# A change to a kernel

A Trainium2 kernel in Tile. Each change is traced through the code before it is run; then its result is given, and at the end why.

## The inputs

From the reference program:

~~~python
D_MODEL = 1024
BATCH = 1
SEQ = 512
DEPTH = 1
ROPE_THETA = 500000.0
POS_OFFSET_MAX = 4096
MLA_HEADS = 8
MLA_NOPE = 64
MLA_ROPE = 32
MLA_V = 64
Q_LORA = 256
KV_LORA = 128
ATTN_QBLOCK = 128
MOBA_HEADS = 8
MOBA_HD = 64
MOBA_ROT = MOBA_HD // 4
MOBA_BLOCK = 256
MOBA_TOPK = 3
MOBA_QCHUNK = 128
MIX_WIDTH = MLA_HEADS * MLA_V + MOBA_HEADS * MOBA_HD
IN_COLS = Q_LORA + KV_LORA + MLA_ROPE + 3 * MOBA_HEADS * MOBA_HD
N_EXPERTS = 32
MOE_TOPK = 4
D_FF = 1024
SWIGLU_LIMIT = 7.0
SWIGLU_ALPHA = 1.702
MOE_BLOCK = 128
DN_ALPHA = (2.0 * DEPTH) ** 0.25
DN_BETA = (8.0 * DEPTH) ** -0.25
kernel_name = 'hymba_mla_moba_gptoss_deepnorm'
~~~

The reference program's inputs, by name, type and shape:

~~~text
x: float32 [1, 512, 1024]
positions: int32 [1, 512]
w_in: float32 [1, 1024, 1952]
q_a_norm: float32 [1, 256]
w_q_b: float32 [1, 256, 768]
kv_a_norm: float32 [1, 128]
w_kv_b: float32 [1, 128, 1024]
w_o: float32 [1, 1024, 1024]
ln1_g: float32 [1, 1024]
ln1_b: float32 [1, 1024]
w_router: float32 [1, 1024, 32]
b_router: float32 [1, 32]
w_gate: float32 [1, 32, 1024, 1024]
b_gate: float32 [1, 32, 1024]
w_up: float32 [1, 32, 1024, 1024]
b_up: float32 [1, 32, 1024]
w_down: float32 [1, 32, 1024, 1024]
b_down: float32 [1, 32, 1024]
ln2_g: float32 [1, 1024]
ln2_b: float32 [1, 1024]
~~~

## The kernel

This version passes the check below. Parts that the changes do not touch are left out, as marked.

~~~python
import math
from contextlib import ExitStack
import numpy as np
import concourse.bass as bass
import concourse.tile as tile
from concourse import mybir
from concourse._compat import with_exitstack
F32 = mybir.dt.float32
F32R = mybir.dt.float32r
BF16 = mybir.dt.bfloat16
I32 = mybir.dt.int32
AF = mybir.ActivationFunctionType
ALU = mybir.AluOpType
AX = mybir.AxisListType
PSUM = bass.MemoryType.PSUM
DRAM = bass.MemoryType.DRAM
P = 128
T = 512
NT = T // P
D = 1024
KD = D // P
E = 32
FF = 1024
DN_ALPHA = 2.0 ** 0.25
NLARGE = 16
NFIX = 2
NEG = -1.0e30
NBMAX = 64
RANK_OF_STEP = [0, 1]
# ... lines 30 to 32 left out
LARGE = [r < NLARGE for r in RANK_OF_STEP]
_C = {}
def _const_array():
    cols = []
    def put(name, a):
        a = np.asarray(a, np.float32)
        off = sum(c.shape[1] for c in cols)
        _C[name] = (off, a.shape[1])
        cols.append(a)
    p = np.arange(P)
    put("ident", np.eye(P))
    put("iota", np.tile(np.arange(T)[None, :], (P, 1)))
    ia = (500000.0 ** (-np.arange(0, 32, 2) / 32.0)).astype(np.float32)
    ib = (500000.0 ** (-np.arange(0, 16, 2) / 16.0)).astype(np.float32)
    put("invrow", np.tile(np.concatenate([ia, ib])[None, :], (P, 1)))
# ... lines 48 to 55 left out
    put("keyrow", np.tile(key[None, :], (P, 1)))
# ... lines 57 to 64 left out
    put("seqrow", np.tile(seq[None, :], (P, 1)))
    put("iodup", np.tile(np.concatenate([np.arange(64)] * 2 + [np.arange(64, 96)] * 4)[None, :], (P, 1)))
    put("j64", np.tile((64.0 * np.arange(8))[None, :], (P, 1)))
    return np.ascontiguousarray(np.concatenate(cols, 1))
CONST = _const_array()
def _const_bf16():
    import ml_dtypes
    p = np.arange(P)
    a = np.concatenate([np.eye(P), np.where(p[None, :] <= p[:, None], 0.0, NEG), p[:, None] < p[None, :],
                        np.ones((P, P))], 1)
    return np.ascontiguousarray(a.astype(ml_dtypes.bfloat16))
CONSTB = _const_bf16()
@with_exitstack
def kernel_body(ctx: ExitStack, tc: tile.TileContext, a: dict, out: bass.AP, dbg=None):
    nc = tc.nc
    dbg = dbg or {}
    V, S, G, PE = nc.vector, nc.scalar, nc.gpsimd, nc.tensor
    cp = ctx.enter_context(tc.tile_pool(name="cp", bufs=1))
    ring = ctx.enter_context(tc.tile_pool(name="ring", bufs=8))
    dr = ctx.enter_context(tc.tile_pool(name="dr", bufs=1, space=DRAM))
    def rtile(name, dt=F32):
        return ring.tile([P, 4096], dt, tag="ring", name=name)
    NW = CONST.shape[1]
    x1d = dr.tile([T, D], F32, name="x1d")
    hxh, hxl = rtile("hxh", F32R), rtile("hxl", F32R)
    hq, hk, hwk, hpt, hwv, hat = (rtile(n) for n in ("hq", "hk", "hwk", "hpt", "hwv", "hat"))
    def k8(ap):
        return ap.rearrange("p (k t) -> p k t", k=KD)
# ... lines 93 to 100 left out
    cst = cp.tile([P, NW], F32, name="cst")
    def C(name):
        o, n = _C[name]
        return cst[:, o:o + n]
    post = cp.tile([P, NT], I32, name="post")
    gT = cp.tile([P, 3], F32, name="gT")
    cstb = cp.tile([P, 4, P], BF16, name="cstb")
    identb, cmaskb, ustrb, onesb = (cstb[:, i, :] for i in range(4))
    epst = cp.tile([P, 3], F32, name="epst")
    dumm = epst[:, 2:3]
    tokc = cp.tile([P, NT - 1, 3], BF16, name="tokc")
# ... lines 112 to 129 left out
    pp = ctx.enter_context(tc.tile_pool(name="pp", bufs=8, space=PSUM))
    def bank(name):
        return pp.tile([P, 512], F32, tag="b", name=name)
    pE = tc.alloc_tile_pool(name="pE", bufs=1, side="right")
    qkT = pE.tile([P, 8, T], F32, name="qkT")
    vmo = pE.tile([P, NT, 512], F32, name="vmo")
    pB = tc.alloc_tile_pool(name="pB", bufs=1)
    def wsplit(src, n, name):
        h = pB.tile([P, 512], F32R, tag="wh", name="h" + name, bufs=3)
        l = pB.tile([P, 512], F32R, tag="wl", name="l" + name, bufs=3)
        S.copy(h[:, 0:n], src)
        V.tensor_tensor(l[:, 0:n], src, h[:, 0:n].bitcast(F32), ALU.subtract)
        return h, l
    def proj_k(ps, k, h, l, n, ts_=range(NT)):
        for t in ts_:
            o = ps[t][:, 0:n]
            tt = slice(t * P, (t + 1) * P)
            PE.matmul(o, xh[:, k, tt], h[:, 0:n], start=(k == 0), stop=False)
            PE.matmul(o, xh[:, k, tt], l[:, 0:n], start=False, stop=False)
            PE.matmul(o, xl[:, k, tt], h[:, 0:n], start=False, stop=(k == KD - 1))
    INV2PI = 1.0 / (2.0 * math.pi)
    MAGIC = 12582912.0
    C1 = 6.28125
    C2 = 2.0 * math.pi - C1
    def sincos(ang, nbuf, sn, cn):
        for dst, sh, off in ((sn, 0.0, 0.0), (cn, 0.25, math.pi / 2)):
            V.tensor_scalar(nbuf, ang, INV2PI, sh, ALU.mult, ALU.add)
            V.tensor_scalar(nbuf, nbuf, MAGIC, None, ALU.add)
            V.tensor_scalar(nbuf, nbuf, MAGIC, None, ALU.subtract)
            yield
            V.scalar_tensor_tensor(dst, nbuf, -C1, ang, ALU.mult, ALU.add)
            V.scalar_tensor_tensor(dst, nbuf, -C2, dst, ALU.mult, ALU.add)
            if off:
                V.tensor_scalar(dst, dst, off, None, ALU.add)
            V.tensor_scalar(dst, dst, 3.1415925, -3.1415925, ALU.min, ALU.max)
            yield
            sins.append(dst)
    cs = pB.tile([P, 2, NT, 24], F32, name="cs")
    posf = pB.tile([P, NT], F32, name="posf")
    ang = pB.tile([P, NT, 24], F32, name="ang")
    nb0 = pB.tile([P, NT, 24], F32, name="nb0")
    sins = []
    def trig():
        V.tensor_copy(posf, post)
        V.tensor_tensor(ang, posf.unsqueeze(2).to_broadcast([P, NT, 24]),
                        C("invrow").unsqueeze(1).to_broadcast([P, NT, 24]), ALU.mult)
        yield from sincos(ang, nb0, cs[:, 1], cs[:, 0])
        V.tensor_scalar(angT, posb_i, C("invT"), None, ALU.mult)
        yield from sincos(angT, nbT, sinT, cosT)
    angT = hk[:, 512:1024]
    nbT = hk[:, 1024:1536]
    sinT = pB.tile([P, T], F32, name="sinT")
    cosT = pB.tile([P, T], F32, name="cosT")
# ... lines 183 to 192 left out
    class Proj:
        def __init__(self):
            self.pend = []
            self.spl = {}
            self.left = 3 * KD * 2
            self.steps = self.gen()
        def adv(self, n=1):
            for _ in range(n):
                next(self.steps, None)
        def split(self, g):
            if g >= 3 * KD or g in self.spl:
                return
            if g == 2 * KD:
                assert prep_done[0]
                nc.sync.dma_start(wV, a["wB"][2])
            w = (wQ, wK, wV)[g // KD]
            self.spl[g] = wsplit(w[:, g % KD, :], 512, f"s{g}")
        def gen(self):
            for ci in range(3):
                ps = [bank(f"pj{ci}{t}") for t in range(NT)]
                for k in range(KD):
# ... lines 214 to 218 left out
                    self.split(g + 1)
                    yield
                    proj_k(ps, k, h, l, 512, (2, 3))
                    self.left -= 1
# ... lines 223 to 225 left out
                    if k < KD - 1:
                        yield
                for t in range(NT):
                    self.evac(ci, t, ps[t])
                if ci:
                    nc.sync.dma_start(wo[ci - 1], a["w_o"][:, 4096 * (ci - 1):4096 * ci])
                yield
        def evac(self, ci, t, ps):
            if ci == 2:
                S.copy(vmo[:, t, :], ps)
                return
            tok = pB.tile([P, 512], F32, tag="tok", name=f"tok{ci}_{t}", bufs=4)
            S.activation(tok, ps, AF.Copy, scale=0.125 if ci == 0 else 1.0)
            tv = tok.rearrange("p (h d) -> p h d", h=8)
            u = pB.tile([P, 8, 2, 8], F32, tag="ropu", name=f"ru{ci}_{t}")
            w_ = pB.tile([P, 8, 2, 8], F32, tag="ropw", name=f"rw{ci}_{t}")
# ... lines 242 to 249 left out
            def tr():
                pt = bank(f"ptok{ci}_{t}")
                for j in range(4):
                    PE.transpose(pt[:, j * P:(j + 1) * P], tok[:, j * P:(j + 1) * P], ident)
                V.tensor_copy(qkT[:, ci * 4:ci * 4 + 4, t * P:(t + 1) * P],
                              pt.rearrange("p (j q) -> p j q", j=4))
            self.pend.append(tr)
    pj = Proj()
    lat = pB.tile([P, NT, 416], F32, name="lat")
    latT = pB.tile([P, 3, T], F32, name="latT")
    junk = pB.tile([P, 256], BF16, name="junk")
    ss = pB.tile([P, 2, NT], F32, name="ss")
    kro = pB.tile([P, NT, 4, 32], F32, name="kro")
    krt = pB.tile([P, 4, NT, 16], F32, name="krt")
    SC_A = 1.0 / math.sqrt(96.0)
    def squares(*ts_):
        for t in ts_:
            S.activation(junk[:, 0:256], pjA[t][:, 0:256], AF.Square, accum_out=ss[:, 0, t:t + 1])
            S.activation(junk[:, 0:128], pjA[t][:, 256:384], AF.Square, accum_out=ss[:, 1, t:t + 1])
# ... lines 269 to 280 left out
    squares(2, 3)
    S.activation(ss[:, 0, :], ss[:, 0, :], AF.Sqrt, scale=1.0 / 256, bias=epst[:, 0:1])
    S.activation(ss[:, 1, :], ss[:, 1, :], AF.Sqrt, scale=1.0 / 128, bias=epst[:, 0:1])
    for t in range(NT):
        S.copy(lat[:, t, 384:416], pjA[t][:, 384:416])
# ... lines 286 to 320 left out
            S.copy(kmT[0:64, h + 1, :], ps[64:128])
        ps = bank(f"pqm{h}")
        for k in range(2):
            PE.matmul(ps, wqv[:, k, h, :], latT[:, k, :], start=(k == 0), stop=(k == 1))
        S.copy(qmT[0:64, h, :], ps[0:64])
        qrt = hpt[:, 512 * (h % 4):512 * (h % 4) + 512]
        V.tensor_tensor(qmT[64:96, h, :], ps[64:96], cosT[64:96], ALU.mult)
        V.tensor_tensor(qrt[64:96], ps[96:128], sinT[96:128], ALU.mult)
        G.tensor_tensor(qmT[64:96, h, :], qmT[64:96, h, :], qrt[64:96], ALU.add)
        pj.adv(1)
    while pj.left > 2 * KD * 2:
        pj.adv(1)
    pj.adv(1)
    for t in range(NT):
        ps = bank(f"pvm{t}")
        PE.matmul(ps, latT[:, 2, t * P:(t + 1) * P], wkvb[:, 512:1024], start=True, stop=True)
        S.copy(vml[:, t, :], ps)
        if t % 2:
            pj.adv(1)
    prep_done[0] = True
    class Unit:
        count = 0
        def __init__(self, pr, i, pool):
            self.pr, self.i, self.pool = pr, i, pool
            self.n = (i + 1) * P
            self.un = Unit.count
            Unit.count += 1
            self.tg = f"{pr}_{i}"
        def scores(self):
            pr, i, n, pool, tg = self.pr, self.i, self.n, self.pool, self.tg
            mla = pr < 4
            qs = slice(i * P, (i + 1) * P)
            self.sc = sc = [bank(f"sc{tg}_{s}") for s in range(2)]
            for s in range(2):
                lo = 64 * s
                if mla:
                    PE.matmul(sc[s][:, :n], qmT[0:96, 2 * pr + s, qs], kmT[0:96, 2 * pr + s, :n],
                              start=True, stop=False)
                else:
                    PE.matmul(sc[s][:, :n], qkT[lo:lo + 64, pr - 4, qs], qkT[lo:lo + 64, pr, :n],
                              start=True, stop=False)
            for s in range(2):
                PE.matmul(sc[s][:, i * P:n], identb, cmaskb, start=False, stop=True)
            nmrs = pool.tile([P, 4], F32, tag="nm", name="nm" + tg, bufs=3)
            self.nm, self.rs = nmrs[:, 0:2], nmrs[:, 2:4]
            self.pb = pb0 if self.un % 2 else pool.tile([P, 2, T], F32, tag="pb", name="pb" + tg)
            for s in range(2):
                V.tensor_reduce(self.nm[:, s:s + 1], sc[s][:, :n], AX.X, ALU.max, negate=True)
            for s in range(2):
                S.activation(self.pb[:, s, :n], sc[s][:, :n], AF.Exp, bias=self.nm[:, s:s + 1], scale=1.0,
                             accum_out=self.rs[:, s:s + 1])
        def norm(self):
            n = self.n
            V.reciprocal(self.rs, self.rs)
            for s in range(2):
                V.tensor_scalar(self.pb[:, s, :n], self.pb[:, s, :n], self.rs[:, s:s + 1], None, ALU.mult)
        def trans(self):
            n, i = self.n, self.i
            self.PT = PTb[self.un % 2]
            for s in range(2):
                pt = bank(f"pt{self.tg}_{s}")
                for j in range(i + 1):
                    PE.transpose(pt[:, j * P:(j + 1) * P], self.pb[:, s, j * P:(j + 1) * P], ident)
                if s == 0:
                    V.tensor_copy(self.PT[:, s, 0:n], pt[:, 0:n])
                else:
                    S.copy(self.PT[:, s, 0:n], pt[:, 0:n])
        def av(self):
            pr, i = self.pr, self.i
            pv = bank("av" + self.tg)
            v, hh = (vml, pr) if pr < 4 else (vmo, pr - 4)
            for j in range(i + 1):
                for s in range(2):
                    c0 = (2 * hh + s) * 64
                    PE.matmul(pv[64 * s:64 * s + 64, 0:P], v[:, j, c0:c0 + 64],
                              self.PT[:, s, j * P:(j + 1) * P], start=(j == 0), stop=(j == i))
            S.copy(attnT[:, pr, i * P:(i + 1) * P], pv[:, 0:P])
    pipe = [None, None]
    def run_units(units, fill):
        for u in units:
            p1, p2_ = pipe
            u.scores()
            if p1 is not None:
                p1.trans()
            fill(u, 0)
            if p2_ is not None:
                p2_.av()
            u.norm()
            fill(u, 1)
            pipe[:] = [u, p1]
    seqB = [(pr, i) for i in range(NT) for pr in range(4)] + [(pr, 0) for pr in range(4, 8)]
    mixps = {}
    def mix(t, k):
        if k == 0:
            mixps[t] = [bank(f"mx{t}{h}") for h in range(2)]
        ps = mixps[t]
        for h in range(2):
            hs = slice(512 * h, 512 * h + 512)
            PE.matmul(ps[h], attnT[:, k, t * P:(t + 1) * P], wo[k // 4][:, k % 4, hs], start=(k == 0),
                      stop=(k == KD - 1))
            if k == KD - 1:
                z = acc[:, t, hs]
                V.scalar_tensor_tensor(z, z, DN_ALPHA, ps[h], ALU.mult, ALU.add)
    def bfill(u, w):
        if u.pr >= 4 or u.i == 3:
            pj.adv(100)
            while pj.pend:
                pj.pend.pop(0)()
            if u.pr >= 4 and w and u.pr < 7:
                mix(0, u.pr - 4)
        else:
            pj.adv(1)
    run_units([Unit(pr, i, pB) for pr, i in seqB], bfill)
    pB.release()
    accp = ctx.enter_context(tc.tile_pool(name="accp", bufs=1))
    acc = accp.tile([P, NT, D], F32, name="acc")
    RT = accp.tile([P, NT, 5, E], BF16, name="RT")
    PG = accp.tile([P, NT, 2 * E], F32, name="PG")
    TTr = accp.tile([P, T], F32R, name="TT")
    TT = TTr.bitcast(F32)
    psel = accp.tile([96, E], BF16, name="psel")
    ordi = accp.tile([1, E], I32, name="ordi")
    nbi = accp.tile([1, 1], I32, name="nbi")
    cnt = accp.tile([P, E + 1], F32, name="cnt")
    rank = accp.tile([P, 1], F32, name="rank")
    capc = accp.tile([P, 1], F32, name="capc")
    nbc = accp.tile([P, 1], F32, name="nbc")
    b3 = accp.tile([96, 2, FF], BF16, name="b3")
    br = accp.tile([P, E], F32, name="br")
    tsn = accp.tile([P, NT, 2], F32, name="tsn")
    xgA = accp.tile([P, KD, 96], F32, name="xgA")
    v0 = accp.tile([P, 6], F32, name="v0")
    sel0 = accp.tile([96, 1], BF16, name="sel0")
    maskd = accp.tile([P, NT, 4, E], BF16, name="maskd")
    pg = accp.tile([P, NT, 4, E], F32, name="pg")
    p2 = tc.alloc_tile_pool(name="p2", bufs=1)
    lng = p2.tile([P, 2, D], F32, name="lng")
    wr = p2.tile([P, KD, E], F32, name="wr")
    bst = [acc[0:96, 2 + i, :] for i in range(2)]
    for i, nm_ in enumerate(("b_gate", "b_up")):
        for r in range(3):
            nc.sync.dma_start(bst[i][32 * r:32 * r + 32, :], a[nm_])
    def ps_gu(name):
        return bank(name)
    def ps_tr(name):
        return bank(name).rearrange("p (a b) -> p a b", a=4)
    def ps_cb(name):
        return [bank(f"{name}c{c}") for c in range(2)]
    def mat64(ps, xt, w, sel, brow, rot=0, ks=range(KD), st=True):
        for k in ks:
            for c in range(2):
                hf = c ^ rot
                PE.matmul(ps[64 * c:64 * c + 64, :], xt[:, k, 0:64], w[k // 4][:, k % 4, hf * 512:(hf + 1) * 512],
                          start=(st and k == 0), stop=(k == KD - 1 and brow is None))
        if brow is not None and ks[-1] == KD - 1:
            for c in range(2):
                PE.matmul(ps[64 * c:64 * c + 64, :], sel.to_broadcast([96, 64]), brow[:, c * 512:(c + 1) * 512],
                          start=False, stop=True)
    def mat32(o, xt, w, sel, brow, ks=range(KD)):
        for k in ks:
            for c in range(4):
                PE.matmul(o[32 * c:32 * c + 32, :], xt[:, k, 64:96], w[k // 4][:, k % 4, c * 256:(c + 1) * 256],
                          start=(k == 0), stop=False)
        if ks[-1] == KD - 1:
            for c in range(4):
                PE.matmul(o[32 * c:32 * c + 32, :], sel.to_broadcast([96, 32]), brow[:, c * 256:(c + 1) * 256],
                          start=False, stop=True)
    def load_acc(t):
        nc.sync.dma_start(acc[:, t, :], a["x"][t * P:(t + 1) * P, :])
    load_acc(0)
    nc.sync.dma_start(lng[:, 0, :], a["ln1_g"].partition_broadcast(P))
    nc.sync.dma_start(lng[:, 1, :], a["ln1_b"].partition_broadcast(P))
    nc.sync.dma_start(wr, a["w_router"])
    nc.sync.dma_start(br, a["b_router"].partition_broadcast(P))
    lnb = p2.tile([P, KD], F32, name="lnb")
    nc.sync.dma_start(lnb, a["ln1_bT"])
    load_acc(1)
    def wload(src, e, name, nchunk=1, halves=(0, 1)):
        sv = src[e].rearrange("o (p k) f -> p (o k f)", p=P)
        ts = []
        for h in halves:
            w = rtile(f"{name}{h}")
            n = 4096 // nchunk
            for c in range(nchunk):
                nc.sync.dma_start(w[:, n * c:n * c + n], sv[:, 4096 * h + n * c:4096 * h + n * c + n])
            ts.append(w.rearrange("p (k f) -> p k f", k=4))
        return ts
    e0 = bass.ds(0, 1)
    early = [wload(a["w_gate"], e0, "wg0"), wload(a["w_up"], e0, "wu0")]
    tk = C("tokid")
    G.tensor_copy(tokc[:, :, 0], tk[:, 0:NT - 1])
    G.tensor_copy(tokc[:, :, 1], tk[:, NT:2 * NT - 1])
    G.memset(tokc[:, :, 2], 1.0)
    def bias_prep(i):
        bs = bst[i]
        S.copy(b3[:, i], bs)
        G.tensor_tensor(bs[32:64], bs[32:64], b3[32:64, i], ALU.subtract)
        G.tensor_tensor(bs[64:96], bs[64:96], b3[64:96, i], ALU.subtract)
        yield
        S.copy(b3[32:64, i], bs[32:64])
        S.copy(b3[64:96, i], bs[64:96])
        G.tensor_tensor(bs[64:96], bs[64:96], b3[64:96, i], ALU.subtract)
        yield
        S.copy(b3[64:96, i], bs[64:96])
        yield
    iota = C("iota")
    oh0 = p2.tile([P, NT - 1, 64], BF16, name="oh0")
    ohx = p2.tile([P, 32], F32, name="ohx")
    sel32 = p2.tile([P, E], F32, name="sel32")
    m0 = p2.tile([P, 1], BF16, name="m0")
    p0 = v0[:, 5:6]
    x1T = qkT[:, 0:4, 0:2 * P]
    x1s, shb = {}, {}
    def router_const():
        pb_ = bank("prc")
        for k in range(KD):
            PE.matmul(pb_[:, 0:E], lnb[:, k:k + 1].to_broadcast([P, P]), wr[:, k, :], start=(k == 0),
                      stop=(k == KD - 1))
        V.tensor_tensor(br, br, pb_[:, 0:E], ALU.add)
        V.tensor_scalar(sel32, iota[:, 0:E], C("eid"), None, ALU.is_equal)
    def gen_ln(t):
        z = acc[:, t, :]
        st = p2.tile([P, 2, 6], F32, tag="lnst", name=f"lnst{t}", bufs=2)
        mv = p2.tile([P, 2], F32, tag="lnmv", name=f"lnmv{t}", bufs=2)
        nb = p2.tile([P, 1], F32, tag="lnnb", name=f"lnnb{t}", bufs=2)
        for h in range(2):
            V.bn_stats(st[:, h, :], z[:, h * 512:(h + 1) * 512])
            if t == NT - 1:
                yield
        V.bn_aggr(mv, st)
        S.activation(nb, mv[:, 1:2], AF.Sqrt, scale=1.0, bias=epst[:, 1:2])
        yield
        for h in range(2):
            hs = slice(512 * h, 512 * h + 512)
            V.scalar_tensor_tensor(z[:, hs], z[:, hs], mv[:, 0:1], lng[:, 0, hs], ALU.subtract, ALU.mult)
        V.reciprocal(nb, nb)
        yield
        for h in range(2):
            pt = bank(f"x1p{t}{h}").rearrange("p (j q) -> p j q", j=4)
            for j in range(4):
                PE.transpose(pt[:, j, :], z[:, (4 * h + j) * P:(4 * h + j + 1) * P], ident)
            S.copy(x1T[:, 2 * h:2 * h + 2, :], pt.rearrange("p (r j) q -> p r (j q)", r=2))
        x1 = x1s[t] = p2.tile([P, D], F32, tag="x1", name=f"x1_{t}")
        for h in range(2):
            hs = slice(512 * h, 512 * h + 512)
            V.scalar_tensor_tensor(x1[:, hs], z[:, hs], nb, lng[:, 1, hs], ALU.mult, ALU.add)
        nc.sync.dma_start(x1d[t * P:(t + 1) * P, :], x1)
        if "x1" in dbg:
            nc.sync.dma_start(dbg["x1"][t * P:(t + 1) * P, :], x1)
        yield
        pl = bank(f"pl{t}")
        for k in range(KD):
            c = k % 4
            PE.matmul(pl[32 * c:32 * c + 32, 0:P], wr[:, k, :], x1T[:, k // 2, k % 2 * P:k % 2 * P + P], start=(k < 4), stop=(k >= 4))
        ls = x1T[:, 0, 0:P]
        V.tensor_copy(ls, pl[:, 0:P])
        S.activation(z, x1, AF.Copy, scale=DN_ALPHA)
        yield
        sh = shb[t] = bank(f"pl2{t}")
        pl2 = sh[:, 256:256 + E]
        PE.matmul(pl2, ls, sel32, start=True, stop=True)
        lg = p2.tile([P, E], F32, tag="lg", name=f"lg{t}")
        V.scalar_tensor_tensor(lg, pl2, nb, br, ALU.mult, ALU.add)
        if "lg" in dbg:
            nc.sync.dma_start(dbg["lg"][:, t, :], lg)
        mx = p2.tile([P, 8], F32, tag="mx8", name=f"mx8{t}")
        mi = p2.tile([P, 8], mybir.dt.uint32, tag="mi8", name=f"mi8{t}")
        tv = p2.tile([P, 4], F32, tag="tv", name=f"tv{t}")
        ts, nv0 = tsn[:, t, 0:1], tsn[:, t, 1:2]
        mif = p2.tile([P, 4], F32, tag="mif", name=f"mif{t}")
        eq = p2.tile([P, 4, E], F32, tag="eq", name=f"eq{t}")
        V.max(mx, lg)
        if t == NT - 1:
            V.tensor_tensor(m0, lg[:, 0:1], mx[:, 3:4], ALU.is_ge)
            yield
            ppx0 = sh[:, 300:301]
            PE.matmul(ppx0, ustrb, m0, start=True, stop=True)
            V.scalar_tensor_tensor(p0, ppx0, 1.0, m0, ALU.add, ALU.mult)
            V.tensor_scalar(ohx, iota[:, 1:33], p0, None, ALU.is_equal)
            yield
        V.max_index(mi, mx, lg)
        V.tensor_copy(mif, mi[:, 0:4])
        V.tensor_tensor(eq, iota[:, 0:E].unsqueeze(1).to_broadcast([P, 4, E]),
                        mif.unsqueeze(2).to_broadcast([P, 4, E]), ALU.is_equal)
        V.tensor_reduce(maskd[:, t, 0, :], eq.rearrange("p k e -> p e k"), AX.X, ALU.max)
        V.tensor_scalar(nv0, mx[:, 0:1], -1.0, None, ALU.mult)
        S.activation(tv, mx[:, 0:4], AF.Exp, bias=nv0, scale=1.0, accum_out=ts)
        S.activation(pg[:, t, 1, :], lg, AF.Exp, bias=nv0, scale=1.0)
        yield
        ppx = sh[:, 320:320 + E]
        PE.matmul(ppx, ustrb, maskd[:, t, 0, :], start=True, stop=(t == 0))
        for t2 in range(t):
            PE.matmul(ppx, onesb, maskd[:, t2, 0, :], start=False, stop=(t2 == t - 1))
        V.scalar_tensor_tensor(pg[:, t, 3, :], ppx, 1.0, maskd[:, t, 0, :], ALU.add, ALU.mult)
        if t < NT - 1:
            V.tensor_scalar(oh0[:, t, :], iota[:, 1:65], pg[:, t, 3, 0:1], None, ALU.is_equal)
        if t == NT - 2:
            yield
        V.tensor_scalar(pg[:, t, 3, :], pg[:, t, 3, :], -1.0, None, ALU.add)
        pos0, va, vb = pg[:, t, 3, 0:1], v0[:, 2:3], v0[:, 3:4]
        if t < NT - 1:
            V.tensor_scalar(va, pos0, 64.0, 32.0, ALU.is_ge, ALU.mult)
            V.tensor_tensor(pos0, pos0, va, ALU.add)
        else:
            V.tensor_scalar(va, p0, 33.0, v0[:, 1:2], ALU.is_ge, ALU.mult)
            V.tensor_scalar(vb, p0, 0.5, 64.0, ALU.is_ge, ALU.mult)
            V.scalar_tensor_tensor(va, va, p0, vb, ALU.add, ALU.add)
            V.tensor_scalar(pos0, va, -1.0, None, ALU.add)
        V.tensor_copy(maskd[:, t, 1:4, :], maskd[:, t, 0:1, :].to_broadcast([P, 3, E]))
        V.reciprocal(ts, ts)
        V.scalar_tensor_tensor(pg[:, t, 0, :], pg[:, t, 1, :], ts, maskd[:, t, 0, :], ALU.mult, ALU.mult)
        V.tensor_copy(pg[:, t, 1:3, :], pg[:, t, 0:1, :].to_broadcast([P, 2, E]))
        yield
    lns = [gen_ln(t) for t in range(NT)]
    bq = (x_ for i in range(2) for x_ in bias_prep(i))
    wd0 = []
    wdv = a["w_down"][e0].rearrange("o (p k) f -> p (o k f)", p=P)
    e1 = bass.ds(1, 1)
    w64 = bank
    def load_d0(h):
        wd0.append(rtile(f"wd0{h}"))
        nc.sync.dma_start(wd0[h], wdv[:, 4096 * h:4096 * h + 4096])
    def ln(t, n=1):
        for _ in range(n):
            next(lns[t])
    def bias():
        next(bq, None)
    def load_acc23():
        load_acc(2)
        load_acc(3)
    FILL = {
        (1, 0): [(mix, 0, 3)], (1, 1): [(mix, 0, 4), (bias,)], (1, 2): [(mix, 0, 5)],
        (1, 3): [(mix, 0, 6), (mix, 0, 7), (ln, 0), (bias,)], (1, 4): [(mix, 1, 0)],
        (1, 5): [(mix, 1, 1), (ln, 0), (bias,)],
        (1, 6): [(router_const,), (mix, 1, 2)], (1, 7): [(mix, 1, 3), (ln, 0), (bias,)],
        (2, 0): [(mix, 1, 4), (ln, 0)], (2, 1): [(mix, 1, 5), (ln, 0), (bias,)], (2, 2): [(mix, 1, 6)],
        (2, 3): [(mix, 1, 7), (ln, 1), (ln, 0), (bias,), (load_acc23,)], (2, 4): [(mix, 2, 0)],
        (2, 5): [(mix, 2, 1), (ln, 1)],
        (2, 6): [(mix, 2, 2)], (2, 7): [(mix, 2, 3), (ln, 1)],
        (3, 0): [(mix, 2, 4), (ln, 1)], (3, 1): [(mix, 2, 5), (ln, 1)], (3, 2): [(mix, 2, 6)],
        (3, 3): [(mix, 2, 7), (ln, 2), (ln, 1)], (3, 4): [(mix, 3, 0), (ln, 2)], (3, 5): [(mix, 3, 1), (ln, 2)],
        (3, 6): [(mix, 3, 2), (ln, 2)], (3, 7): [(mix, 3, 3), (ln, 2)],
    }
    def run_fill(fs):
        for f, *args_ in fs:
            f(*args_)
    def cfill(u, w):
        q = 2 * (u.pr - 4) + w
        run_fill(FILL[u.i, q])
    run_units([Unit(pr, i, p2) for i in range(1, NT) for pr in range(4, 8)], cfill)
    def gather_early():
        px0 = bank("px0")
        for t in range(NT - 1):
            PE.matmul(px0[0:64, 0:2], oh0[:, t, :], tokc[:, t, 0:2], start=(t == 0), stop=(t == NT - 2))
        for t in range(NT - 1):
            PE.matmul(px0[:, 8:9], onesb, maskd[:, t, 0, 0:1], start=(t == 0), stop=(t == NT - 2))
        i0 = p2.tile([64, 1], F32, name="i0")
        ii0 = p2.tile([64, 1], I32, name="ii0")
        V.tensor_reduce(i0, px0[0:64, 0:2], AX.X, ALU.add)
        V.tensor_copy(ii0, i0)
        xg = p2.tile([P, 2, T], F32, tag="pb", name="xg0").rearrange("p a b -> p (a b)")
        G.indirect_dma_start(out=xg[0:64], out_offset=None, in_=x1d[0:(NT - 1) * P, :],
                             in_offset=bass.IndirectOffsetOnAxis(ap=ii0, axis=0))
        V.tensor_copy(v0[:, 0:1], px0[:, 8:9])
        V.tensor_scalar(v0[:, 1:2], v0[:, 0:1], -64.0, 0.0, ALU.add, ALU.max)
        return xg
    def rows64(xg):
        xv = xg.rearrange("n (p k) -> n k p", k=KD)
        for h in range(2):
            pt = ps_tr(f"pxg0{h}")
            for j in range(4):
                PE.transpose(pt[:, j, 0:64], xv[0:64, 4 * h + j, :], ident[0:64, 0:64])
            if h == 0:
                S.copy(xgA[:, 0:4, 0:64], pt[:, :, 0:64])
            else:
                V.tensor_copy(xgA[:, 4:8, 0:64], pt[:, :, 0:64])
    u7, u6 = pipe
    load_d0(0)
    mix(3, 4)
    u7.trans()
    ln(2)
    xg0 = gather_early()
    u6.av()
    mix(3, 5)
    for _ in lns[2]:
        pass
    u7.av()
    load_d0(1)
    early.append([t_.rearrange("p (k f) -> p k f", k=4) for t_ in wd0])
    S.activation(dumm, epst[:, 0:1], AF.Sqrt)
    if "attnT" in dbg:
        nc.sync.dma_start(dbg["attnT"], attnT)
    mix(3, 6)
    rows64(xg0)
    for h in range(2):
        hs = slice(512 * h, 512 * h + 512)
        ps = mixps[3][h]
        PE.matmul(ps, attnT[:, 7, 3 * P:4 * P], wo[1][:, 3, hs], start=False, stop=True)
        z = acc[:, 3, hs]
        V.scalar_tensor_tensor(z, z, DN_ALPHA, ps, ALU.mult, ALU.add)
        ln(3)
    next1 = [wload(a["w_gate"], e1, "wg1", halves=(0,))]
    V.tensor_scalar(sel0, C("eid")[0:96], 0.0, None, ALU.is_equal)
    pg0 = bank("pg0")
    def g64(*ks):
        mat64(pg0, xgA, early[0], sel0, b3[:, 0, :], ks=ks)
    ln(3, 2)
    S.activation(dumm, epst[:, 0:1], AF.Exp)
    G.tensor_copy(RT[:, :, 0, :], tk[:, 0:NT].unsqueeze(2).to_broadcast([P, NT, E]))
    G.tensor_copy(RT[:, :, 1, :], tk[:, NT:].unsqueeze(2).to_broadcast([P, NT, E]))
    g64(0, 1, 2)
    ln(3)
    next1[0] += wload(a["w_gate"], e1, "wg1", halves=(1,))
    g64(3)
    ln(3)
    g64(4)
    ln(3)
    g64(5)
    ln(3)
    g64(6)
    x3v = x1s[NT - 1].rearrange("n (p k) -> n k p", k=KD)
    px3 = shb[NT - 1]
    for k in range(KD):
        PE.matmul(px3[:, 32 * k:32 * k + 32], x3v[:, k, :], ohx, start=(k == 0), stop=(k == KD - 1))
    S.copy(xgA[:, :, 64:96], px3[:, 0:256].rearrange("p (k n) -> p k n", k=KD))
    g64(7)
    for _ in lns[3]:
        pass
    p2.release()
    pE.release()
    p3 = ctx.enter_context(tc.tile_pool(name="p3", bufs=1))
    xgB = p3.tile([P, KD, 96], F32, name="xgB")
    bd3 = p3.tile([96, D], F32R, name="bd3")
    Y = [p3.tile([P, 2, 512], F32R, name=f"Y{i}") for i in range(2)]
    Z = [p3.tile([P, 4, 256], F32R, name=f"Z{i}") for i in range(2)]
    ip = p3.tile([P, 2], F32, name="ip")
    iz = p3.tile([P, 4], F32, name="iz")
    Yo = [z_.rearrange("p a b -> p (a b)").rearrange("p (a b) -> p a b", a=2) for z_ in Z]
    ipo = iz[:, 0:2]
    def bdown_load():
        b = p3.tile([P, D], F32, tag="xg", name="bds")[0:96]
        for r in range(3):
            nc.sync.dma_start(b[32 * r:32 * r + 32], a["b_down"])
        return b
    def bdown_prep(b):
        S.copy(bd3, b)
        V.tensor_tensor(bd3[32:64], b[32:64], bd3[32:64].bitcast(F32), ALU.subtract)
    def route_oh(n, posc, large):
        No = 256 if large else 128
        oh = p3.tile([P, NT, 256], BF16, tag="oh", name=f"oh{n}")
        V.tensor_tensor(oh[:, :, 0:No], C("iodup")[:, 0:No].unsqueeze(1).to_broadcast([P, NT, No]),
                        posc.to_broadcast([P, NT, No]), ALU.is_equal)
        return oh
    def route_tiles(n):
        xs = p3.tile([P, 2, 8], F32, tag="xs", name=f"xs{n}", bufs=3)
        ix = p3.tile([P, 2], F32, tag="ix", name=f"ix{n}", bufs=4)
        gt = p3.tile([P, 2], F32, tag="gt", name=f"gt{n}", bufs=4)
        ii = p3.tile([96, 1], I32, tag="ii", name=f"ii{n}", bufs=3)
        return xs, ix, gt, ii
    def route_mm(px, oh, rhs_t, large, n):
        for c in range(2 if large else 1):
            for t in range(NT):
                PE.matmul(px[:, 8 * c:8 * c + n], oh[:, t, 128 * c:128 * c + 128], rhs_t(t),
                          start=(t == 0), stop=(t == NT - 1))
    def gather(n, ii, ix, large):
        Cn = 96 if large else 64
        V.tensor_copy(ii[0:64], ix[0:64, 0:1])
        if large:
            V.tensor_copy(ii[64:96], ix[64:96, 1:2])
        xg = p3.tile([P, D], F32, tag="xg", name=f"xg{n}")
        G.indirect_dma_start(out=xg[0:Cn], out_offset=None, in_=x1d,
                             in_offset=bass.IndirectOffsetOnAxis(ap=ii[0:Cn], axis=0))
        return xg
    def route_info(n, oh, rhs_t, large):
        px = ps_tr(f"px{n}").rearrange("p a b -> p (a b)")
        route_mm(px, oh, rhs_t, large, 5)
        nx = 2 if large else 1
        xs, ix, gt, ii = route_tiles(n)
        V.tensor_copy(xs[:, 0:nx, 0:5], px[:, 0:16].rearrange("p (a b) -> p a b", a=2)[:, 0:nx, 0:5])
        V.tensor_tensor(ix[:, 0:nx], xs[:, 0:nx, 0], xs[:, 0:nx, 1], ALU.add)
        V.tensor_reduce(gt[:, 0:nx], xs[:, 0:nx, 2:5], AX.X, ALU.add)
        return ii, ix, gt
    def route(n, oh, rhs_t, large):
        ii, ix, gt = route_info(n, oh, rhs_t, large)
        return gather(n, ii, ix, large), ix, gt
    def load_x(n, xg, large):
        Cn = 96 if large else 64
        xgT = (xgA, xgB)[n % 2]
        xv = xg.rearrange("n (p k) -> n k p", k=KD)
        for h in range(2):
            pt = ps_tr(f"pxg{n}{h}")
            for j in range(4):
                PE.transpose(pt[:, j, 0:Cn], xv[0:Cn, 4 * h + j, :], ident[0:Cn, 0:Cn])
            S.copy(xgT[:, 4 * h:4 * h + 4, 0:Cn], pt[:, :, 0:Cn])
        return xgT
    def matd32(ps, ht, wd, lam, ks):
        for k in ks:
            for c in range(4):
                q = (c - lam) % 4
                PE.matmul(ps[32 * c:32 * c + 32, 0:256], ht[:, k, :], wd[k // 4][:, k % 4, q * 256:(q + 1) * 256],
                          start=(k == 0), stop=(k == KD - 1))
    def swi_g1(n, pgt, N):
        g = p3.tile([P, N], F32, tag=f"g{N}", name=f"g{n}")
        sg = p3.tile([P, 512], F32, tag="sg", name=f"sg{n}")[:, 0:N]
        V.tensor_scalar(g, pgt, 7.0, None, ALU.min)
        S.activation(sg, g, AF.Sigmoid, scale=1.702)
        return g, sg
    def swi_g2(g, sg):
        V.tensor_tensor(g, g, sg, ALU.mult)
    def swi_u(n, g, pup, N):
        u = p3.tile([P, 512], F32, tag="sg", name=f"u{n}") if N == 512 else \
            p3.tile([P, N], F32, tag=f"u{N}", name=f"u{n}")
        V.tensor_scalar(u, pup, 7.0, -7.0, ALU.min, ALU.max)
        V.scalar_tensor_tensor(u, u, 1.0, g, ALU.add, ALU.mult)
        return u
    class Combine:
        def __init__(self, pair, grp, t, first):
            self.pair, self.grp, self.t, self.first = pair, grp, t, first
        def prep(self):
            ts_ = slice(self.t * P, (self.t + 1) * P)
            self.ohp = p3.tile([P, 2, P], F32R, tag="ohp", name=f"ohp{self.pair}_{self.t}")
            for c in range(2):
                V.tensor_scalar(self.ohp[:, c, :], iota[:, ts_], ip[:, c:c + 1], None, ALU.is_equal)
            if self.grp is not None:
                self.ohz = p3.tile([P, 4, P], F32R, tag="ohz", name=f"ohz{self.pair}_{self.t}")
                for q in range(4):
                    V.tensor_scalar(self.ohz[:, q, :], iota[:, ts_], iz[:, q:q + 1], None, ALU.is_equal)
        def mm(self):
            ts_ = slice(self.t * P, (self.t + 1) * P)
            self.cb = cb = ps_cb(f"cb{self.pair}_{self.t}")
            if self.first:
                for c in range(2):
                    PE.matmul(cb[c], TTr[0:96, ts_], bd3[:, c * 512:(c + 1) * 512], start=True, stop=False)
            for c in range(2):
                for pi in range(2):
                    PE.matmul(cb[c], self.ohp[:, c, :], Y[pi][:, c, :],
                              start=(not self.first and pi == 0), stop=(self.grp is None and pi == 1))
            if self.grp is not None:
                for q in range(4):
                    for pi in range(2):
                        PE.matmul(cb[q // 2][:, (q % 2) * 256:(q % 2 + 1) * 256], self.ohz[:, q, :],
                                  Z[pi][:, q, :], start=False, stop=(pi == 1 and q % 2 == 1))
        def add(self):
            for c in range(2):
                av = acc[:, self.t, c * 512:(c + 1) * 512]
                V.tensor_tensor(av, av, self.cb[c], ALU.add)
    def combine_single(n, t):
        cb = ps_cb(f"cs{n}_{t}")
        ts_ = slice(t * P, (t + 1) * P)
        ohp = p3.tile([P, 2, P], F32R, tag="ohp", name=f"ohs{n}_{t}", bufs=1)
        for c in range(2):
            V.tensor_scalar(ohp[:, c, :], iota[:, ts_], ipo[:, c:c + 1], None, ALU.is_equal)
        for c in range(2):
            r = slice(64 * c, 64 * c + 64)
            for pi in range(2):
                PE.matmul(cb[c], ohp[r, c, :], Yo[pi][r, c, :], start=(pi == 0), stop=(pi == 1))
        for c in range(2):
            av = acc[:, t, c * 512:(c + 1) * 512]
            V.tensor_tensor(av, av, cb[c], ALU.add)
    def emit_y(pd, ix, gt, par, Yt, ipt):
        for c in range(2):
            r = slice(64 * c, 64 * c + 64)
            hf = c ^ par
            S.activation(Yt[0][r, hf, :], pd[r], AF.Copy, scale=gt[r, 0:1])
            V.scalar_tensor_tensor(Yt[1][r, hf, :], pd[r], gt[r, 0:1], Yt[0][r, hf, :].bitcast(F32),
                                   ALU.mult, ALU.subtract)
            V.tensor_copy(ipt[r, hf:hf + 1], ix[r, 0:1])
    def transpose_h(n, h):
        hT = p3.tile([P, KD, 64], F32, tag="hT", name=f"hT{n}")
        pt = ps_tr(f"pht{n}")
        for j in range(4):
            PE.transpose(pt[:, j, :], h[:, j * P:(j + 1) * P], ident)
        S.copy(hT.rearrange("p (c j) n -> p c j n", c=2), pt.rearrange("p j (c n) -> p c j n", c=2))
        return hT
    nop2 = lambda: None
    def step_small(n, par, xt, sel, wg, wu, wd, ix, gt, cbs, pre=nop2, mid=nop2):
        if cbs:
            cbs[0].prep()
        pre()
        pg_ = ps_gu(f"pg{n}")
        mat64(pg_, xt, wg, sel, b3[:, 0, :])
        g, sg = swi_g1(n, pg_, 512)
        if cbs:
            cbs[0].mm()
# ... lines 905 to 944 left out
    def large_tail(n, par, lam, xt, sel, g, gz, sgz, pu_, puz, wu, wd, ig, mid2, mid3, mid4, end):
# ... lines 946 to 954 left out
        hT3 = p3.tile([P, KD, 32], F32, tag="hT3", name=f"hT3{n}")
# ... lines 956 to 977 left out
    def ov_mat(ps, xt, src, es, sel, brow):
        sv = src[es].rearrange("o (p k) f -> p (o k f)", p=P)
        w = [outb.rearrange("p (k f) -> p k f", k=4)] * 2
        for h in range(2):
            nc.sync.dma_start(outb, sv[:, 4096 * h:4096 * h + 4096])
            mat64(ps, xt, w, sel, brow, ks=range(4 * h, 4 * h + 4))
    def overflow(nv):
        tbd = dr.tile([NBMAX, P, 10], F32, name="tbd")
# ... lines 986 to 1029 left out
        with tc.For_i(0, nv, 1) as i:
            row = p3.tile([P, 10], F32, name="ovrow")
            nc.sync.dma_start(row, tbd[bass.ds(i, 1)].rearrange("o p f -> p (o f)"))
            ei = p3.tile([1, 1], I32, name="ovei")
# ... lines 1034 to 1036 left out
            sel = p3.tile([96, 1], BF16, name="ovsel")
            V.tensor_copy(sel, row[0:96, 8:9])
            rt = p3.tile([P, NT, 5], BF16, name="ovrt")
            gr_ = p3.tile([P, NT], F32, name="ovgr")
# ... lines 1041 to 1079 left out
    def lstep(s):
        e = nc.sync.value_load(ordi[0:1, s:s + 1], min_val=0, max_val=E - 1)
        es = bass.ds(e, 1)
        return (wload(a["w_gate"], es, f"wg{s}"), wload(a["w_up"], es, f"wu{s}"),
                wload(a["w_down"], es, f"wd{s}"))
    def roh(s):
        return route_oh(s, PG[:, :, s:s + 1], LARGE[s])
    def rstep(s, oh):
        return route(s, oh, lambda t: RT[:, t, :, s], LARGE[s])
# ... lines 1089 to 1096 left out
    def sct(n, rows=P):
        o = scr_off[0]
        scr_off[0] += n
        return scr[0:rows, o:o + n]
# ... lines 1101 to 1141 left out
    lp = p3.tile([P, 20], F32, name="lp")
# ... lines 1143 to 1184 left out
    def ln2_stats(t):
        st = p3.tile([P, 2, 6], F32, tag="lnst", name=f"lnst2{t}", bufs=2)
        mv = p3.tile([P, 2], F32, tag="lnmv", name=f"lnmv2{t}", bufs=4)
        nb = p3.tile([P, 2], F32, tag="lnnb", name=f"lnnb2{t}", bufs=4)
        for h in range(2):
            V.bn_stats(st[:, h, :], acc[:, t, h * 512:(h + 1) * 512])
        V.bn_aggr(mv, st)
        S.activation(nb[:, 0:1], mv[:, 1:2], AF.Sqrt, scale=1.0, bias=epst[:, 1:2])
        lnv[t] = mv, nb
    def ln2_apply(t, mode, later=None):
# ... lines 1195 to 1198 left out
        for h in range(2):
# ... lines 1200 to 1203 left out
            if mode[h] == "A":
# ... lines 1205 to 1207 left out
                continue
            S.activation(o, z, AF.Identity, scale=nb[:, 0:1], bias=nb[:, 1:2])
            G.tensor_tensor(o, o, gg, ALU.mult)
            if mode[h] == "C":
# ... lines 1212 to 1214 left out
            def add(o=o, bb=bb, ov=ov):
                V.tensor_tensor(o, o, bb, ALU.add)
                nc.sync.dma_start(ov, o)
            later.append(add)
    def step_last(xt, sel, wg, wu, wd, ix, gt):
        n = E - 1
        sm = p3.tile([P, 256], F32, tag="u256", name="lsm")
        pavg, hfc, pm, mvl, mus, dl, sd, idf = (sm[:, o:o + w] for o, w in (
            (0, P), (128, 1), (129, 1), (130, 2), (132, 2), (134, 1), (135, 1), (136, 1)))
        idx = p3.tile([P, 1], I32, name="idx")
        stl = p3.tile([P, 6], F32, name="stl")
        ohl = p3.tile([P, NT, P], F32R, tag="ohz", name="ohl")
# ... lines 1227 to 1240 left out
        def comb(t):
            cb = ps_cb(f"cl{t}")
            for c in range(2):
                r = slice(64 * c, 64 * c + 64)
                for pi in range(2):
                    PE.matmul(cb[c], ohl[r, t, :], Y[pi][r, c, :], start=(pi == 0), stop=(pi == 1))
            for c in range(2):
                av = acc[:, t, c * 512:(c + 1) * 512]
                V.tensor_tensor(av, av, cb[c], ALU.add)
        def rows(ts):
            for t in ts:
                for c in range(2):
                    PE.matmul(pd[64 * c:64 * c + 64, :], ohf[:, t, :], acc[:, t, c * 512:(c + 1) * 512],
                              start=(t == 0), stop=False)
# ... lines 1255 to 1286 left out
        V.scalar_tensor_tensor(dl, dl, dl, mus[:, 1:2], ALU.mult, ALU.add)
        S.activation(sd, dl, AF.Sqrt, scale=1.0, bias=epst[:, 1:2])
        res = p3.tile([P, 512], F32, tag="g512", name="res")
        V.scalar_tensor_tensor(res, pd, mus[:, 0:1], gl[:, 0, :], ALU.subtract, ALU.mult)
# ... lines 1291 to 1296 left out
    def redo(nv):
# ... lines 1298 to 1301 left out
        for t in range(NT):
# ... lines 1303 to 1306 left out
            for c in range(2):
                av = acc[:, t, c * 512:(c + 1) * 512]
                V.scalar_tensor_tensor(av, av, oh[:, T + t:T + t + 1], cb[c], ALU.mult, ALU.add)
        overflow(nv)
        S.activation(dumm, epst[:, 0:1], AF.Sqrt)
# ... lines 1312 to 1314 left out
    ohf = p3.tile([P, NT, 64], F32, name="ohf")
# ... lines 1316 to 1332 left out
        def ld(s=s):
            if s + 1 < E:
                xts[s + 1] = load_x(s + 1, routed[s + 1][0], LARGE[s + 1])
            if s + 2 < E:
                routed[s + 2] = rstep(s + 2, ohs.pop(s + 2))
        def oh_(s=s):
            if s + 2 < E:
                ohs[s + 2] = roh(s + 2)
                if s + 2 == E - 1:
                    G.tensor_copy(ohf, ohs[s + 2][:, :, 0:64])
# ... lines 1343 to 1345 left out
            def mid0():
                routed[1] = rstep(1, roh(1))
                ohs[0] = roh(0)
            def mid30():
                bdown_prep(bds)
                ig0.extend(route_info(0, ohs.pop(0), lambda t: RT[:, t, :, 0], True))
                late_prep()
                oh_()
# ... lines 1354 to 1420 left out
def kernel(**inputs):
# ... lines 1422 to 1426 left out
    aps = {k: nc.dram_tensor(k, v.shape, mybir.dt.from_np(v.dtype), kind="ExternalInput").ap()
           for k, v in arrs.items()}
    o = nc.dram_tensor("out_0_dram", (T, D), F32, kind="ExternalOutput").ap()
# ... lines 1430 to 1434 left out
~~~

## The check

Each version is built for the chip and then run in the instruction-level simulator with its race detector on. The run must end, and the outputs must be finite and agree with the reference within bounds. A version can fail by a data race, a semaphore race, a deadlock, NaN or inf, wrong values, a read of memory that it has not written, or a refusal by the build. The simulator fills memory that was never written with NaN and refuses most reads of bytes that still belong to an earlier tile. Tile gives a tile its slot at its first write; tiles of one tag take their slots in the order in which the code first writes them, while other ready work may be reordered; a deadlock over slots is found when the kernel is built.

## Change 1, to the kernel above

~~~diff
--- before.py
+++ after.py
@@ -518,6 +518,7 @@
         G.tensor_tensor(bs[64:96], bs[64:96], b3[64:96, i], ALU.subtract)
         yield
         S.copy(b3[32:64, i], bs[32:64])
+        yield
         S.copy(b3[64:96, i], bs[64:96])
         G.tensor_tensor(bs[64:96], bs[64:96], b3[64:96, i], ALU.subtract)
         yield
@@ -654,11 +655,10 @@
         (1, 5): [(mix, 1, 1), (ln, 0), (bias,)],
         (1, 6): [(router_const,), (mix, 1, 2)], (1, 7): [(mix, 1, 3), (ln, 0), (bias,)],
         (2, 0): [(mix, 1, 4), (ln, 0)], (2, 1): [(mix, 1, 5), (ln, 0), (bias,)], (2, 2): [(mix, 1, 6)],
-        (2, 3): [(mix, 1, 7), (ln, 1), (ln, 0), (bias,), (load_acc23,)], (2, 4): [(mix, 2, 0)],
-        (2, 5): [(mix, 2, 1), (ln, 1)],
-        (2, 6): [(mix, 2, 2)], (2, 7): [(mix, 2, 3), (ln, 1)],
-        (3, 0): [(mix, 2, 4), (ln, 1)], (3, 1): [(mix, 2, 5), (ln, 1)], (3, 2): [(mix, 2, 6)],
-        (3, 3): [(mix, 2, 7), (ln, 2), (ln, 1)], (3, 4): [(mix, 3, 0), (ln, 2)], (3, 5): [(mix, 3, 1), (ln, 2)],
+        (2, 3): [(ln, 0), (bias,)], (2, 4): [(mix, 1, 7), (ln, 1)],
+        (2, 5): [(mix, 2, 0), (bias,)], (2, 6): [(mix, 2, 1), (ln, 1)], (2, 7): [(mix, 2, 2), (bias,), (load_acc23,)],
+        (3, 0): [(mix, 2, 3), (ln, 1)], (3, 1): [(mix, 2, 4), (mix, 2, 5), (ln, 1)], (3, 2): [(mix, 2, 6), (ln, 1)],
+        (3, 3): [(ln, 1)], (3, 4): [(mix, 2, 7), (ln, 2)], (3, 5): [(mix, 3, 0), (mix, 3, 1), (ln, 2)],
         (3, 6): [(mix, 3, 2), (ln, 2)], (3, 7): [(mix, 3, 3), (ln, 2)],
     }
     def run_fill(fs):
@@ -696,12 +696,13 @@
                 V.tensor_copy(xgA[:, 4:8, 0:64], pt[:, :, 0:64])
     u7, u6 = pipe
     load_d0(0)
+    ln(2)
     mix(3, 4)
     u7.trans()
+    u6.av()
     ln(2)
+    mix(3, 5)
     xg0 = gather_early()
-    u6.av()
-    mix(3, 5)
     for _ in lns[2]:
         pass
     u7.av()
~~~

### Trace

1. The diff, hunk by hunk.
 - `bias_prep` gains a `yield` between `S.copy(b3[32:64, i], bs[32:64])` and `S.copy(b3[64:96, i], bs[64:96])`. Buffers: `b3`, `bst` (a view of `acc[0:96, 2+i]`).
 - `FILL` rows (2,3) to (3,5) move `mix`, `ln`, `bias` and `load_acc23`. Touched: `mixps` banks (tag "b"), `attnT`, `acc`, `x1T`, and p2 tags with few buffers.
 - The tail now runs `ln(2)`, `mix(3,4)`, `u7.trans()`, `u6.av()`, `ln(2)`, `mix(3,5)`, `gather_early()`.

2. Bias segments. Each `bias_prep(i)` now has 4 segments, so `bq` needs 8 calls. Calls occur at (1,1), (1,3), (1,5), (1,7), (2,1), (2,3), (2,5), (2,7): 8. Call 5 starts i=1 and call 8 runs its last `S.copy(b3[64:96, i], bs[64:96])`. In (2,7) the list is `(bias,), (load_acc23,)`, so the DMA over `acc[:, 2:4]` is traced after every `bst` read. `next(bq, None)` drops nothing.

3. Is x loaded before row block 2 is updated? `load_acc(2)` is at (2,7). The first use of `acc[:, 2]` as z is in `mix(2,7)` at (3,4). Block 3 is first updated after the tail. The load comes first in both cases.

4. Generator counts. Blocks 0 and 1 have 6 yields: statistics, centring, x1, logits copy, softmax, final. A seventh `next` would raise StopIteration. `ln(0)`: (1,3), (1,5), (1,7), (2,0), (2,1), (2,3), which is 6. `ln(1)`: (2,4), (2,6), (3,0), (3,1), (3,2), (3,3), which is 6. Block 2 has 7 because of `if t == NT - 2: yield`. Its calls are (3,4), (3,5), (3,6), (3,7), then two in the tail: 6, and the loop over `lns[2]` takes the rest. No call overruns.

5. Does `gather_early` see complete inputs? It reads `oh0[:, 0:3]`, `maskd[:, 0:3, 0, 0:1]` and `x1d` rows 0 to 383. For block 2, `maskd` is written in segment 5 and `oh0` in segment 6, both before the call. The x1d DMA is in segment 3 at (3,6). Everything it reads has a writer earlier in trace order.

6. Mix against its `attnT` producer. `run_units` issues a unit's `av` two units later, between fills 0 and 1.
 - (7,1): between (2,2) and (2,3); `mix(1,7)` is at (2,4).
 - (4,2): between (2,4) and (2,5); `mix(2,4)` is at (3,1).
 - (5,2): between (2,6) and (2,7); `mix(2,5)` is at (3,1).
 - (6,2): between (3,0) and (3,1); `mix(2,6)` is at (3,2).
 - (7,2): between (3,2) and (3,3); `mix(2,7)` is at (3,4).
 - (4,3) and (5,3) finish by (3,7); `mix(3,4)` and `mix(3,5)` are in the tail. `u6.av()` precedes `mix(3,6)`, and `u7.av()` precedes the written-out k=7 product.
 Indices 0 to 3 come from `seqB`. For blocks 1, 2 and 3 every k appears once: block 2 runs 0 (2,5), 1 (2,6), 2 (2,7), 3 (3,0), 4 and 5 (3,1), 6 (3,2), 7 (3,4). No term is lost or repeated.

7. Does each layer norm follow its sum? (2,4) lists `mix(1,7)` before `ln(1)`; (3,4) lists `mix(2,7)` before `ln(2)`. Both orders are right.

8. Could 8 banks run out? Mix groups do not overlap: block 1 closes at (2,4) and block 2 opens at (2,5); block 2 closes at (3,4) and block 3 opens at (3,5). Two banks are held. The `pl2` bank is held from segment 5 to 6. Score, transpose, `av` and `x1p` banks are read within their own call. In the tail, `mixps[3]` (2) and `pl2` of block 2 (1), plus two `pt` banks of `u7.trans()` and one `av` bank, make 6. No slot waits on a later reader.

9. Single-buffer reuse. `x1` is written in segment 3 and last read in segment 4; `ln(0)` to `ln(2)` are now disjoint in time. `x1T` for block 1 is rewritten at (3,0), after block 0's `ls` matmul at (2,1); for block 2 at (3,6), after block 1's at (3,2). The qkT columns it overlays hold queries for i of 0 and 1, whose last scores precede (1,7).

10. Tail buffers. `u6` has count 30 and `u7` 31, so `PTb[0]` and `PTb[1]` differ and `u7.trans()` before `u6.av()` clobbers nothing. `xg0` takes tag "pb" after unit 30's tile, whose transposes ran in unit 31. `load_d0(0)` may await a ring tile; which one is in left-out lines, but its last readers involve no later sync DMA in the printed tail.

11. Weighing. No fault was found: the counts, producers and banks all close. The riskiest new access is `load_acc23` overwriting `bst`, closed by the eighth `(bias,)` directly ahead of it in (2,7). The forecast is a pass.

Verdict before the run: it passes the check (chance of passing: 93 in 100).

### Result

The version passed the check.

## Why change 1 passed

A near version read memory that it had not written, or went out of bounds:

~~~text
RuntimeError: Attempt to read data for sbuf tensor oh0_1611 (id: 178) accessed memory that's potentially conflicting with
  - tok1_1_878 (line 237, id: 107)
~~~

From that version to this one:

~~~diff
--- before.py
+++ after.py
@@ -697,10 +697,11 @@
     u7, u6 = pipe
     load_d0(0)
+    ln(2)
     mix(3, 4)
     u7.trans()
+    u6.av()
     ln(2)
-    u6.av()
+    mix(3, 5)
     xg0 = gather_early()
-    mix(3, 5)
     for _ in lns[2]:
         pass
~~~

The fragile place is `gather_early()`, which multiplies `oh0[:, t, :]` for t = 0, 1, 2. For block 2 that slice is written only in the sixth segment of `gen_ln`: `V.tensor_scalar(oh0[:, t, :], iota[:, 1:65], ...)` sits after the yield that follows the softmax.

The new `FILL` advances block 2 four times: (3,4), (3,5), (3,6) and (3,7). The tail must supply two more `ln(2)` before `xg0 = gather_early()`. It does, so the sixth segment is written in program order ahead of the read.

The near version has the same `FILL` but a single `ln(2)` in the tail. Block 2 had then run five segments. Its `maskd` was written, while its `oh0` slice was left to `for _ in lns[2]`, after the gather. The message fits: a read of `oh0_1611` meets bytes of `tok1_1_878`, a `tok` tile from the released pool `pB`. It does not name the slice, but slices 0 and 1 were written by the sixth segments at (2,3) and (3,3), so slice 2 follows from the count.

The deciding rule is the checker's, confirmed by the message: most reads of bytes still belonging to an earlier tile are refused, and this matmul's read of `oh0` is one. The added `ln(2)` cures it; the moves of `u6.av()` and `mix(3, 5)` do not bear on this read.

On a chip. No chip run of this version is shown, and a pass in the simulator leaves that open.

The trace in hindsight. The forecast was right. Steps 4 and 5 decided it: block 2 has seven segments, six run before the gather, and the `oh0` write is in the sixth.

The recount agrees on the eight bias calls, the six calls each for blocks 0 and 1, the `av` positions, and unit counts 30 and 31.

The ring remark in step 10, "its last readers involve no later sync DMA in the printed tail", rested on left-out lines. The pass settles for the build that no slot deadlock arises there, and that the banks suffice. Step 5 did not say how narrow the margin is: one call fewer fails.

To carry over. When a change moves calls that advance a generator, number its yields for each block, including conditional ones such as `if t == NT - 2`. Then check that the segment writing each tile is reached before the code outside the generator reads it.
